# A change to a kernel

A Trainium2 kernel in raw Bass. Each change is traced through the code before it is run; then its result is given, and at the end why.

## The inputs

From the reference program:

~~~python
D_MODEL = 1024
BATCH = 1
SEQ = 512
DEPTH = 2
CHUNK = 64
N_MIXERS = 4
GROUP_WIDTH = D_MODEL // N_MIXERS
MIX_WIDTH = N_MIXERS * GROUP_WIDTH
GM_HEADS = 4
GM_HEAD_DIM = GROUP_WIDTH // GM_HEADS
GM_BLOCK = 128
MLA_HEADS = 4
MLA_NOPE_DIM = 64
MLA_ROPE_DIM = 32
MLA_QK_DIM = MLA_NOPE_DIM + MLA_ROPE_DIM
MLA_V_DIM = GROUP_WIDTH // MLA_HEADS
MLA_Q_RANK = 192
MLA_KV_RANK = 128
ROPE_THETA = 10000.0
ATTN_BLOCK = 128
S5_GROUP = 16
S5_GROUPS = GROUP_WIDTH // S5_GROUP
S5_STATE = 64
S5_DT_MIN = 1e-3
S5_DT_MAX = 1e-1
HG_HEADS = 4
HG_DK = GROUP_WIDTH // HG_HEADS
HG_DV = GROUP_WIDTH // HG_HEADS
D_FF = 2816
CONV_W = 3
DN_ALPHA = (2 * DEPTH) ** 0.25
DN_BETA = (8 * DEPTH) ** -0.25
ADA_SCALE = 0.25
IN_SIZES = (GROUP_WIDTH, GROUP_WIDTH, MLA_Q_RANK, MLA_KV_RANK, MLA_ROPE_DIM,
            GROUP_WIDTH, GROUP_WIDTH, GROUP_WIDTH, GROUP_WIDTH, GROUP_WIDTH)
IN_COLS = sum(IN_SIZES)
IN_SPLITS = tuple(sum(IN_SIZES[:i + 1]) for i in range(len(IN_SIZES) - 1))
~~~

The reference program's inputs, by name, type and shape:

~~~text
x: float32 [1, 512, 1024]
c: float32 [1, 1024]
ln_in_g: float32 [1024]
ln_in_b: float32 [1024]
hg_lb_logits: float32 [2, 256]
w_ada: float32 [2, 1024, 6144]
b_ada: float32 [2, 6144]
w_in: float32 [2, 1024, 2144]
gm_ln_g: float32 [2, 256]
gm_ln_b: float32 [2, 256]
gm_ws: float32 [2, 4, 128, 128]
gm_bs: float32 [2, 4, 128]
mla_q_norm: float32 [2, 192]
mla_kv_norm: float32 [2, 128]
mla_w_uq: float32 [2, 192, 384]
mla_w_ukv: float32 [2, 128, 512]
s5_a_re: float32 [2, 16, 64]
s5_a_im: float32 [2, 16, 64]
s5_b_re: float32 [2, 16, 64, 16]
s5_b_im: float32 [2, 16, 64, 16]
s5_c_re: float32 [2, 16, 16, 64]
s5_c_im: float32 [2, 16, 16, 64]
s5_d: float32 [2, 256]
s5_log_step: float32 [2, 16]
s5_w_glu: float32 [2, 256, 256]
s5_b_glu: float32 [2, 256]
hg_norm_g: float32 [2, 256]
merge_g: float32 [2, 1024]
w_out: float32 [2, 1024, 1024]
ln1_g: float32 [2, 1024]
ln1_b: float32 [2, 1024]
w_up: float32 [2, 1024, 5632]
conv_w: float32 [2, 3, 5632]
conv_b: float32 [2, 5632]
w_down: float32 [2, 2816, 1024]
ln2_g: float32 [2, 1024]
ln2_b: float32 [2, 1024]
~~~

## The kernel

This version passes the check below. Parts that the changes do not touch are left out, as marked.

~~~python
from contextlib import ExitStack
# ... lines 2 to 7 stand in the diff
AX_X = mybir.AxisListType.X
P = 128
D = 1024
T = 512
L = 2
KD = D // P
NB = T // P
CHUNK = 64
NCH = T // CHUNK
# ... lines 17 to 25 left out
ST = 8
# ... lines 27 to 63 stand in the diff
      ("s5_cre", ST * 16), ("s5_cim", ST * 16), ("s5_sre", ST), ("s5_sim", ST), ("s5_sls", ST),
      ("s5_d", CT), ("w_glu", CT * GW), ("b_glu", CT), ("hg_lb", CT * L), ("hg_sel", CT * L), ("hg_g", CT),
# ... lines 66 to 72 stand in the diff
        at[name] = (o, n)
        o += n
    return at, o
# ... lines 76 to 96 stand in the diff
        g2p = sb("g2p", [P, KD])
# ... lines 98 to 104 stand in the diff
            a = taken[0] if at is None else at
            if at is None:
                taken[0] += n
            assert a + n <= SCRATCH, a + n
            return scr[:, a:a + n]
        def tiles(ap, n, w=T):
            return ap.rearrange("p (n w) -> p n w", w=w)
# ... lines 112 to 131 left out
        s50 = taken[0]
# ... lines 133 to 140 left out
        qe = tiles(carve(CT * T, s50 + 3 * CT * T), CT)
        pp = tiles(carve(2 * T, s50 + 8 * T), 2)
# ... lines 143 to 160 stand in the diff
                   "s5_y", "s5_gelu", "s5_glu", "s5_gate", "s5_done"),
            **sems("hg_f", "hg_lnf", "hg_b", "hg_arg", "hg_exp", "hg_ke", "hg_ktr", "hg_ktok", "hg_u", "hg_s", "hg_zero",
                   "hg_larg", "hg_lexp", "hg_lqk", "hg_lmm", "hg_lcp", "hg_omm", "hg_osq", "hg_done"),
            **sems("r_sq", "r_stat", "r_var", "r_sd", "r_diag", "r_bcast", "r_used"),
            **sems("q_mm", "q_out", "k_mm", "k_out", "v_mm", "v_out", "sc_mm", "sc_max", "sc_exp", "sc_norm", "pt_mm", "pt_out",
# ... lines 166 to 171 stand in the diff
            return pa[:, o + a:o + (w if n is None else a + n)]
# ... lines 173 to 175 left out
        def c_f(name, a=0, n=None):
            o, w = CF_AT[name]
            return cf[:, o + a:o + (w if n is None else a + n)]
        ident = c_f("ident")
        ones = c_f("ones")
# ... lines 181 to 187 left out
        def wait_apart(eng, s, value):
            eng.wait_ge(s, value)
            carry[eng]()
        class Chain:
            def __init__(self, eng, s, per_layer):
                self.eng, self.s, self.per, self.l, self.n, self.base = eng, s, per_layer, 0, 0, 0
            def post(self, ins):
                self.n += 1
                ins.then_inc(self.s, 1)
                return ins
            def settle(self):
                self.eng.wait_ge(self.s, self.l * self.per + (self.base + self.n))
# ... lines 200 to 206 left out
            def close(self, ins):
                assert self.per > self.n, self.n
# ... lines 209 to 240 stand in the diff
            sp.wait_ge(S["out_done"], 16)
        @block.tensor
        def _(pe):
            mm = nc.tensor.matmul
            carry[pe] = lambda: mm(banks[7][:, 63:64], ones, ones[:, 0:1], start=True, stop=True)
# ... lines 246 to 252 stand in the diff
                    for k in range(nk):
# ... lines 254 to 285 stand in the diff
                        pe.wait_ge(S["proj_out"], l * NPROJ + U1 + 1)
                    else:
                        pe.wait_ge(S["s5_pin"], l * ST + t)
# ... lines 289 to 301 left out
                for j in range(NPROJ):
# ... lines 303 to 323 left out
                    else:
                        for k in range(KD):
                            last = mm(bank[:, :], w[:, k, :], hm[:, k, :], start=(k == 0), stop=(k == KD - 1))
# ... lines 327 to 337 stand in the diff
                        s5_c(j - 6)
                pe.wait_ge(S["s5_gelu"], l * CT + CT)
                pe.wait_ge(S["proj_out"], l * NPROJ + NPROJ)
# ... lines 341 to 407 left out
                row_stats(qe[:, 0:1, :], 1, P, 76, ones[:, 0:1]).then_inc(S["r_stat"], 1)
                pe.wait_ge(S["r_diag"], l * 7 + 3)
# ... lines 410 to 416 stand in the diff
                    if h == 0:
# ... lines 418 to 486 left out
                for g in range(4):
                    last = row_stats(hm[:, 2 * g:2 * g + 2, :], 2, P, 96 + NB * g, ones[:, 0:1])
                last.then_inc(S["r_stat"], 1)
# ... lines 490 to 535 stand in the diff
            carry[v] = lambda: V.memset(idle_col(), 0.0)
            ch = Chain(v, S["dve_chain"], 1024)
            def norm(n):
                v.wait_ge(S["ln_stat"], n)
                mean, sq, var, rstd, mr = (st[:, 4 * i:4 * i + 4] for i in range(5))
                ch.post(V.tensor_scalar(mean, banks[7][:, 64:68], 1.0 / D, None, ALU.mult))
                ch.link(V.tensor_scalar(sq, banks[7][:, 68:72], 1.0 / D, 1e-5, ALU.mult, ALU.add))
                ch.link(V.tensor_tensor(var, mean, mean, ALU.mult))
                ch.link(V.tensor_tensor(var, sq, var, ALU.subtract))
                V.tensor_scalar(var, var, 1e-5, None, ALU.max).then_inc(S["ln_var"], 1)
                v.wait_ge(S["ln_sd"], n)
                ch.link(V.reciprocal(rstd, var))
                ch.link(V.tensor_tensor(mr, mean, rstd, ALU.mult))
                for b in range(NB):
                    ch.post(V.tensor_scalar(dg[:, 0, b * P:(b + 1) * P], ident, rstd[:, b:b + 1], None, ALU.mult))
                for b in range(NB):
                    ins = V.tensor_scalar(dg[:, 1, b * P:(b + 1) * P], ident, mr[:, b:b + 1], None, ALU.mult)
                ins.then_inc(S["ln_diag"], 1)
                v.wait_ge(S["ln_bcast"], n)
                for k in range(KD):
                    ch.post(V.tensor_tensor(xa[:, k, :], xa[:, k, :], banks[0][:, :], ALU.mult))
# ... lines 557 to 562 stand in the diff
                    .then_inc(S["r_var"], 1)
                v.wait_ge(S["r_sd"], n_sd)
                ch.link(V.reciprocal(st[:, dst:dst + width], st[:, dst:dst + width]))
            def diagonals(r, cols, last_inc):
                for b in range(NB):
                    ins = V.tensor_scalar(dg[:, r, b * P:(b + 1) * P], ident, st[:, cols[b]:cols[b] + 1], None, ALU.mult)
                if last_inc:
                    ins.then_inc(S["r_diag"], 1)
# ... lines 571 to 577 stand in the diff
            V.memset(small[:, 91:92], 0.0).then_inc(S["layer_done"], 1)
            with v.Fori(0, L) as l:
                ch.layer(l)
                v.wait_ge(S["ln_x"], (2 * l + 1) * KD)
                v.wait_ge(S["para_in"], 16 * l + 16)
                W = lambda i: sp_[:, i * P:(i + 1) * P]
# ... lines 584 to 628 left out
                        ch.post(V.tensor_scalar(bd[:, r, :, 64 * g:64 * g + 64], src, c_f("pair", g, 1), None, ALU.mult))
                for r, nm in ((0, "s5_cre"), (1, "s5_cim")):
                    src = p_a(nm).rearrange("p (s n) -> p s n", n=16)
# ... lines 632 to 640 left out
                for j in range(L):
                    ins = V.tensor_tensor(small[:, 46 + 2 * j:48 + 2 * j], lg[:, :, j], small[:, 44:46], ALU.subtract)
                ins.then_inc(S["s5_par"], 1)
# ... lines 644 to 646 left out
                ch.link(V.tensor_tensor(small[:, 52:54], small[:, 48:50], small[:, 50:52], ALU.mult))
# ... lines 648 to 655 stand in the diff
                    v.wait_ge(S["s5_b"], l * ST + t + 1)
                    v.wait_ge(S["s5_tab"], l * ST + t + 1)
                    if t:
                        v.wait_ge(S["s5_bp"], l * ST + t)
# ... lines 660 to 677 left out
                def s5_skip(c):
# ... lines 679 to 694 stand in the diff
                                ALU.mult).then_inc(S["ln_par"], 1)
                v.wait_ge(S["proj_out"], l * NPROJ + F1 + 1)
# ... lines 697 to 702 left out
                for c in range(CT):
                    ins = V.tensor_scalar(bc[:, c, :], bc[:, c, :], 2.0 ** -63, None, ALU.max)
# ... lines 705 to 863 left out
                for c in range(CT):
                    for b in range(NB):
                        cols = slice(b * P, (b + 1) * P)
# ... lines 867 to 869 left out
                for c in range(CT):
                    ins = V.tensor_tensor(ym[:, c, :], ym[:, c, :], kc[:, c, :], ALU.mult)
                    ins.then_inc(S["gm_done"], 1)
                rows_rstd(l * 3 + 3, l * 3 + 3, 96, 16, 1.0 / GW, 1e-6, 24)
                for g in range(4):
                    if g >= 2:
                        v.wait_ge(S["r_bcast"], l * 9 + 5 + g - 1)
                    diagonals(g % 2, [24 + 4 * g + b for b in range(NB)], True)
# ... lines 878 to 899 stand in the diff
                        m = i * 4 + r
                        v.wait_ge(S["up_tap"], l * (2 * KF) + i * 4 + r + 1)
                        dst, bank = cv[:, r, :], banks[2 + r]
                        V.scalar_tensor_tensor(dst[:, 1:T], bank[:, 0:T - 1], pb[:, bass.ds(m * 3 + (o + 1), 1)],
                                               dst[:, 1:T], ALU.mult, ALU.add).then_inc(S["up_mid"], 1)
                        v.wait_ge(S["up_mid"], l * (2 * KF) + i * 4 + (r + 1))
                        V.scalar_tensor_tensor(dst[:, 2:T], bank[:, 0:T - 2], pb[:, bass.ds(m * 3 + o, 1)],
                                               dst[:, 2:T], ALU.mult, ALU.add).then_inc(S["up_conv"], 1)
                        if r % 2:
# ... lines 909 to 917 stand in the diff
                ch.close(V.memset(idle_col(), 0.0))
        @block.scalar
        def _(a):
# ... lines 921 to 931 stand in the diff
                for k in range(KD):
                    a.wait_ge(S["ln_normed"], (n - 1) * KD + (k + 1))
# ... lines 934 to 942 stand in the diff
                a.wait_ge(S["para_in"], 16 * l + 16)
                A(W(0), p_a("s5_ls"), ACT.Exp)
                A(small[:, 24:32], p_a("s5_sls"), ACT.Exp).then_inc(S["s5_ang"], 1)
# ... lines 946 to 1046 left out
                a.wait_ge(S["gm_done"], l * CT + CT)
                A(hm[:, 0, :], ym[:, 0, :], ACT.Square)
# ... lines 1049 to 1056 stand in the diff
                        m = i * 4 + r
                        a.wait_ge(S["up_h"], l * KF + i * 2 + (r // 2 + 1))
                        wait_apart(a, S["up_mm"], l * (2 * KF) + i * 4 + r + 1)
                        A(cv[:, r, :], banks[2 + r][:, :], ACT.Identity, scale=pb[:, bass.ds(m * 3 + (o + 2), 1)],
                          bias=pb[:, bass.ds(m + ob, 1)]).then_inc(S["up_tap"], 1)
# ... lines 1062 to 1068 stand in the diff
            G = nc.gpsimd
            carry[g] = lambda: G.tensor_tensor(idle_col(), c_f("half_pi"), c_f("half_pi"), ALU.add)
            g.wait_ge(S["const_in"], 16)
# ... lines 1072 to 1079 left out
            with g.Fori(0, L) as l:
# ... lines 1081 to 1102 left out
                for t in range(ST + 1):
                    if t < ST:
                        add_in(t)
                    if t:
# ... lines 1107 to 1113 stand in the diff
    import concourse.bacc as _bacc
    from concourse.bass_utils import run_bass_kernel_spmd as _run
    a = {k: np.asarray(v) for k, v in inputs.items()}
    def cols(v):
        return np.swapaxes(v.reshape(*v.shape[:-1], -1, P), -1, -2)
    def chunks(w, nk=KD):
        n = w.shape[2] // P
        return w.reshape(L, nk, P, n, P).transpose(0, 3, 2, 1, 4)
# ... lines 1122 to 1125 left out
    krs = np.concatenate([kr[:, :, ROPE // 2:], kr[:, :, :ROPE // 2]], 2)
# ... lines 1127 to 1133 stand in the diff
        return out
# ... lines 1135 to 1167 left out
    pack = lambda names: np.concatenate([par[n].reshape(L, P, w) for n, w in names], 2)
# ... lines 1169 to 1176 left out
    const = {
        "rope_c": rc, "rope_s": rs, "iota": np.tile(t, (P, 1)), "reset": np.tile(t % CHUNK != 0, (P, 1)),
        "ident": np.eye(P), "ones": np.ones((P, P)), "head": head, "nhead": 0.0 - head,
        "pair": np.stack([(p // 16) % 2 == g for g in range(2)], 1), "half_pi": np.full((P, 1), 1.5707963),
        "mask_q": np.tile(p < CHUNK, (P, 1)), "mask_k": np.tile(np.where(p >= CHUNK, NEG, 0.0), (P, 1)),
    }
    s_, t_ = p[:, None], p[None, :]
# ... lines 1184 to 1195 stand in the diff
    for n, v in arrays.items():
# ... lines 1197 to 1200 left out
        args.append(nc.dram_tensor(f"in_{n}", v.shape, mybir.dt.from_np(v.dtype), kind="ExternalInput").ap())
    args.append(nc.dram_tensor("out_0", (P, KD, T), F32, kind="ExternalOutput").ap())
# ... lines 1203 to 1206 left out
~~~

## The check

Each version is built for the chip and then run in the instruction-level simulator with its race detector on. The run must end, and the outputs must be finite and agree with the reference within bounds. A version can fail by a data race, a semaphore race, a deadlock, NaN or inf, wrong values, a read of memory that it has not written, or a refusal by the build. The simulator fills memory that was never written with NaN and refuses most reads of bytes that still belong to an earlier tile.

## Change 1, to the kernel above

~~~diff
--- before.py
+++ after.py
@@ -2,6 +2,7 @@
 import concourse.bass as bass
 from concourse import mybir
 F32 = mybir.dt.float32
+F32R = mybir.dt.float32r
 I32 = mybir.dt.int32
 ALU = mybir.AluOpType
 ACT = mybir.ActivationFunctionType
@@ -27,37 +28,38 @@
 DFF = 2816
 KF = DFF // P
 NP2 = KF // 2
-DK = KF // 2
 ALPHA = (2 * L) ** 0.25
 SCALE = float(QK) ** -0.5
 LEVELS = [32, 16, 8, 4, 2, 1]
 NEG = -1.0e30
 MAGIC = 12582912.0
 TWO_PI = 6.283185
-MOD_A, MOD_B, MOD_C = 16, 24, 8
 (U0, U1, F0, F1, Q0, Q1, I0, I1, G0, G1, CKV, CQ0, CQ1, AV0, AV1, AU0, AU1) = range(17)
 NPROJ = 17
-def chunk_order():
-    order = [("ada", j) for j in range(MOD_A)]
-    b = MOD_A
-    for j in range(NPROJ):
-        order.append(("win", j))
-        for _ in range(2 if j < MOD_B - NPROJ else 1):
-            order.append(("ada", b))
-            b += 1
-    order += [("out", m) for m in range(KD)]
-    order += [("ada", b + m) for m in range(MOD_C)]
-    order += [("up", m) for m in range(2 * KF)]
-    order += [("down", m) for m in range(2 * KD)]
-    return order
-ORDER = chunk_order()
+ORDER = [("win", j) for j in range(NPROJ)] + [("out", m) for m in range(KD)] + \
+    [("up", m) for m in range(2 * KF)] + [("down", k) for k in range(KF)]
 POS = {c: n for n, c in enumerate(ORDER)}
 RING = 4
+AHEAD = RING - 1
+SLOT = KD * P
 NCHUNK = len(ORDER)
 NVIRT = -(-NCHUNK // RING) * RING
 SLOT_TOTAL = [len(range(s, NCHUNK, RING)) for s in range(RING)]
-SCRATCH = 26000
-SLOT = DK * P
+FIRST_OUT, FIRST_UP, FIRST_DOWN = POS[("out", 0)], POS[("up", 0)], POS[("down", 0)]
+NSPLIT = NCHUNK - FIRST_OUT
+SCRATCH = 24064
+MOD_L = 48
+MOD_PRE = MOD_BODY = L * MOD_L // (L + 1)
+MOD_EARLY = 8
+ARING = 2
+assert MOD_PRE * (L + 1) == L * MOD_L and MOD_PRE % ARING == 0
+DOWN_DONE = [KD - 1] + list(range(KD - 1))
+def mods_after(j):
+    if j < MOD_EARLY // 2:
+        return range(2 * j, 2 * j + 2)
+    if 6 <= j < 6 + ST:
+        return range(MOD_EARLY + 3 * (j - 6), MOD_EARLY + 3 * (j - 5))
+    return range(0)
 PA = [("b_ada", 48), ("gm_g", GW), ("gm_b", GW), ("gm_ws", HEADS * P), ("gm_bs", CT * P),
       ("q_norm", 2), ("kv_norm", 1), ("w_uq", 2 * HEADS * QK), ("w_uqs", 2 * HEADS * ROPE), ("w_ukv", 2 * GW),
       ("s5_are", CT * 64), ("s5_aim", CT * 64), ("s5_ls", CT * 64), ("s5_bre", CT * 64), ("s5_bim", CT * 64),
@@ -66,7 +68,7 @@
       ("merge", KD), ("ln1_g", KD), ("ln1_b", KD)]
 PB = [("conv_w", 3 * 2 * KF), ("conv_b", 2 * KF), ("ln2_g", KD), ("ln2_b", KD), ("ln2_a", 1)]
 CF = [("rope_c", T), ("rope_s", T), ("iota", T), ("reset", T), ("ident", P), ("ones", P), ("head", 2), ("nhead", 2),
-      ("pair", 2), ("half_pi", 1), ("mask_q", P), ("mask_k", P), ("levels", 7 * P), ("c", KD), ("lng", KD), ("lnb", KD)]
+      ("pair", 2), ("half_pi", 1), ("mask_q", P), ("mask_k", P), ("levels", 7 * P), ("lng", KD), ("lnb", KD)]
 def offsets(pack):
     at, o = {}, 0
     for name, n in pack:
@@ -76,21 +78,27 @@
 PA_AT, PA_N = offsets(PA)
 PB_AT, PB_N = offsets(PB)
 CF_AT, CF_N = offsets(CF)
-def trunk(nc, x, consts, par_a, par_b, w_ada, w_in, w_out, w_up, w_down, out):
+def trunk(nc, x, consts, c_row, par_a, par_b, w_ada, w_in, w_out, w_up, w_down, out):
     ctx = ExitStack()
     with ctx:
         def sb(name, shape, dt=F32):
             return ctx.enter_context(nc.sbuf_tensor(name, shape, dt))
         banks = [ctx.enter_context(nc.psum_tensor(f"bank{i}", [P, T], F32)) for i in range(8)]
+        def twins(name, shape):
+            with nc.sbuf_tensor(name, shape, F32) as plain:
+                pass
+            return plain, sb(name + "_r", shape, F32R)
         xa = sb("xa", [P, KD, T])
-        hm = sb("hm", [P, KD, T])
-        ym = sb("ym", [P, KD, T])
-        ring = sb("ring", [P, RING, SLOT])
+        hm, hm_r = twins("hm", [P, KD, T])
+        ym, ym_r = twins("ym", [P, KD, T])
+        ring, ring_r = twins("ring", [P, RING, SLOT])
+        ada = sb("ada", [P, ARING, D])
+        silu_c = sb("silu_c", [P, D])
+        mods = sb("mods", [P, L * MOD_L])
         pa = sb("pa", [P, PA_N])
         pb = sb("pb", [P, PB_N])
         cf = sb("cf", [P, CF_N])
-        silu_c = sb("silu_c", [P, KD])
-        mod = sb("mod", [P, 48])
+        mod = sb("mod", [P, 40])
         s1c = sb("s1c", [P, KD])
         s2c = sb("s2c", [P, KD])
         g1p = sb("g1p", [P, KD])
@@ -98,7 +106,7 @@
         ga = sb("ga", [P, 2, KD])
         st = sb("st", [P, 64])
         small = sb("small", [P, 96])
-        scr = sb("scr", [P, SCRATCH])
+        scr, scr_r = twins("scr", [P, SCRATCH])
         idle = sb("idle", [P, 128])
         taken = [0]
         def carve(n, at=None):
@@ -143,18 +151,25 @@
         qk2 = tiles(carve(2 * T, s50 + 12 * T), 2)
         bd = carve(2 * CT * P).rearrange("p (r c n) -> p r c n", r=2, n=P)
         cbd = carve(2 * ST * 32).rearrange("p (r s n) -> p r s n", r=2, n=32)
-        sp_ = carve(12 * P)
+        sp_ = carve(12 * P, s50 + 6 * T)
         dg = tiles(carve(2 * T), 2)
+        yh = tiles(scr_r[:, 0:KD * T], KD)
+        wh0 = KF * T
+        wh = tiles(scr_r[:, wh0:wh0 + RING * SLOT], RING, SLOT)
         hf = tiles(carve(KF * T, 0), KF)
-        cv = tiles(carve(6 * T, KF * T), 6)
-        assert (KF + 6) * T <= taken[0] - 2 * T
+        cv0 = wh0 + RING * SLOT
+        cv = tiles(carve(6 * T, cv0), 6)
+        hs0 = cv0 + 6 * T
+        hs = tiles(scr_r[:, hs0:hs0 + 4 * T], 4)
+        assert hs0 + 4 * T <= taken[0] - 2 * T and taken[0] == SCRATCH
         def sems(*names):
             return {n: ctx.enter_context(nc.semaphore(n)) for n in names}
+        ada_in = [ctx.enter_context(nc.semaphore(f"ada_in{i}")) for i in range(ARING)]
         landed = [ctx.enter_context(nc.semaphore(f"landed{i}")) for i in range(RING)]
         S = {
-            **sems("const_in", "para_in", "parb_in", "x_in", "chunk_used", "layer_done", "mixers_done", "out_done"),
+            **sems("const_in", "para_in", "parb_in", "x_in", "chunk_used", "c_in", "layer_done", "mixers_done", "out_done"),
             **sems("dve_chain", "act_chain", "pool_chain"),
-            **sems("silu_ready", "mod_a", "mod_b", "mod_c", "mod_ready", "ln_par", "ln_sq", "ln_stat", "ln_var", "ln_sd",
+            **sems("silu_ready", "ada_used", "mod_ready", "ln_par", "ln_sq", "ln_stat", "ln_var", "ln_sd",
                    "ln_diag", "ln_bcast", "ln_normed", "ln_x", "h_ready", "resid_mm", "resid"),
             **sems("proj_mm", "proj_out"),
             **sems("s5_ang", "s5_trig", "s5_par", "s5_turn", "s5_tab", "s5_b", "s5_pin", "s5_bp", "s5_pout", "s5_h", "s5_c",
@@ -166,6 +181,7 @@
                    "pv_mm", "mla_done"),
             **sems("gm_var", "gm_sd", "gm_vn", "gm_mm", "gm_done"),
             **sems("up_mm", "up_tap", "up_mid", "up_conv", "up_silu", "up_h"),
+            **sems("w_hi", "w_lo", "y_out", "y_hi", "y_lo", "h_hi", "h_lo", "f_hi", "f_lo", "down_mm"),
         }
         def p_a(name, a=0, n=None):
             o, w = PA_AT[name]
@@ -209,32 +225,38 @@
                 ins.then_inc(self.s, self.per - self.n)
         @block.sync
         def _(sp):
+            sp.dma_start(silu_c[:, :], c_row).then_inc(S["c_in"], 16)
             sp.dma_start(cf[:, :], consts).then_inc(S["const_in"], 16)
             sp.dma_start(xa[:, :, :], x).then_inc(S["x_in"], 16)
+            for i in range(MOD_PRE):
+                if i >= ARING:
+                    sp.wait_ge(S["ada_used"], i - ARING + 1)
+                sp.dma_start(ada[:, i % ARING, :], w_ada[0, i]).then_inc(ada_in[i % ARING], 16)
             with sp.Fori(0, L) as l:
                 sp.wait_ge(S["mixers_done"], l + 1)
                 sp.dma_start(pa[:, :], par_a[l]).then_inc(S["para_in"], 16)
                 def load(n):
                     kind, j = ORDER[n]
                     sp.wait_ge(S["chunk_used"], l * NVIRT + (n + 1))
-                    src = {"ada": w_ada, "win": w_in, "out": w_out, "up": w_up, "down": w_down}[kind]
-                    w = SLOT if kind == "down" else KD * P
-                    sp.dma_start(ring[:, n % RING, 0:w], src[l, j]).then_inc(landed[n % RING], 16)
-                first_up = POS[("up", 0)]
-                for n in range(first_up):
+                    src = {"win": w_in, "out": w_out, "up": w_up, "down": w_down}[kind]
+                    sp.dma_start(ring[:, n % RING, :], src[l, j]).then_inc(landed[n % RING], 16)
+                for n in range(FIRST_UP):
                     load(n)
-                    if n == MOD_A + 4:
+                    if n == 4:
                         sp.wait_ge(S["layer_done"], l + 1)
                         sp.dma_start(pb[:, :], par_b[l]).then_inc(S["parb_in"], 16)
-                used0 = sp.snap(l * NVIRT + (first_up + 1))
+                    for i in mods_after(n):
+                        sp.wait_ge(S["ada_used"], l * MOD_BODY + (MOD_PRE + i - ARING + 1))
+                        sp.dma_start(ada[:, i % ARING, :], w_ada[l + 1, i]).then_inc(ada_in[i % ARING], 16)
+                used0 = sp.snap(l * NVIRT + (FIRST_UP + 1))
                 with sp.Fori(0, NP2) as i:
                     used = sp.snap(used0 + i * 4)
                     need = [used] + [sp.snap(used + r) for r in range(1, 4)]
                     for r in range(4):
-                        n = first_up + r
+                        n = FIRST_UP + r
                         sp.wait_ge(S["chunk_used"], need[r])
-                        sp.dma_start(ring[:, n % RING, 0:KD * P], w_up[l, i * 4 + r]).then_inc(landed[n % RING], 16)
-                for n in range(POS[("down", 0)], NCHUNK):
+                        sp.dma_start(ring[:, n % RING, :], w_up[l, i * 4 + r]).then_inc(landed[n % RING], 16)
+                for n in range(FIRST_DOWN, NCHUNK):
                     load(n)
             sp.wait_ge(S["ln_x"], (2 * L + 1) * KD)
             sp.dma_start(out, xa[:, :, :]).then_inc(S["out_done"], 16)
@@ -246,7 +268,13 @@
             def chunk(l, n):
                 need = l * (16 * SLOT_TOTAL[n % RING]) + 16 * (n // RING + 1)
                 pe.wait_ge(landed[n % RING], need)
-                return ring[:, n % RING, 0:SLOT].rearrange("p (k m) -> p k m", m=P)
+                return ring[:, n % RING, :].rearrange("p (k m) -> p k m", m=P)
+            def parts(n):
+                return [a[:, n % RING, :].rearrange("p (k m) -> p k m", m=P) for a in (wh, ring_r)]
+            def thrice(dst, w_hi, w_lo, x_hi, x_lo, start, stop):
+                first = mm(dst, w_hi, x_hi, start=start, stop=False)
+                mm(dst, w_lo, x_hi, start=False, stop=False)
+                return first, mm(dst, w_hi, x_lo, start=False, stop=stop)
             def row_stats(src, nk, rows, col, rhs):
                 w = rhs.shape[-1]
                 for b in range(NB):
@@ -254,32 +282,27 @@
                         last = mm(banks[7][:, col + w * b:col + w * (b + 1)], src[0:rows, k, b * P:(b + 1) * P],
                                   rhs, start=(k == 0), stop=(k == nk - 1))
                 return last
-            def norm(n):
-                pe.wait_ge(S["ln_sq"], n * KD)
-                row_stats(xa, KD, P, 64, ones[:, 0:1])
-                row_stats(hm, KD, P, 68, ones[:, 0:1]).then_inc(S["ln_stat"], 1)
+            def norm_stats(before, n, k):
+                pe.wait_ge(S["ln_sq"], before * KD + (n + 1))
+                for src, col in ((xa, 64), (hm, 68)):
+                    for b in range(NB):
+                        last = mm(banks[7][:, col + b:col + b + 1], src[:, k, b * P:(b + 1) * P], ones[:, 0:1],
+                                  start=(n == 0 and col + b == 64), stop=(n == KD - 1), skip_group_check=True)
+                if n == KD - 1:
+                    last.then_inc(S["ln_stat"], 1)
+            def norm_spread(n):
                 pe.wait_ge(S["ln_diag"], n)
                 for r in range(2):
                     last = mm(banks[r][:, :], ones, dg[:, r, :], start=True, stop=True)
                 last.then_inc(S["ln_bcast"], 1)
-            def mod_cols(l, j0, j1, bank=7):
-                for j in range(j0, j1):
-                    w = chunk(l, POS[("ada", j)])
-                    for k in range(KD):
-                        last = mm(banks[bank][:, j:j + 1], w[:, k, :], silu_c[:, k:k + 1],
-                                  start=(k == 0), stop=(k == KD - 1))
-                        if k == 0:
-                            last.then_inc(S["chunk_used"], 1)
-                return last
             pe.wait_ge(S["const_in"], 16)
             mm(banks[7][:, 63:64], ones, ones[:, 0:1], start=True, stop=True).then_inc(S["chunk_used"], RING - 1)
-            norm(1)
-            pe.wait_ge(S["silu_ready"], 1)
+            for k in range(KD):
+                norm_stats(0, k, k)
+            norm_spread(1)
             with pe.Fori(0, L) as l:
-                mod_cols(l, 0, MOD_A).then_inc(S["mod_a"], 1)
                 for k in range(KD):
                     pe.wait_ge(S["h_ready"], (2 * l) * KD + (k + 1))
-                b_next = MOD_A
                 def s5_b(t):
                     if t == 0:
                         pe.wait_ge(S["s5_par"], 1 + l)
@@ -327,11 +350,6 @@
                             if k == 0:
                                 last.then_inc(S["chunk_used"], 1)
                     last.then_inc(S["proj_mm"], 1)
-                    n_b = 2 if j < MOD_B - NPROJ else 1
-                    last = mod_cols(l, b_next, b_next + n_b)
-                    if j == NPROJ - 1:
-                        last.then_inc(S["mod_b"], 1)
-                    b_next += n_b
                     if 3 <= j < 3 + ST:
                         s5_b(j - 3)
                     if 6 <= j < 6 + ST:
@@ -410,7 +428,7 @@
                 for r in range(2):
                     last = mm(banks[2 + r][:, :], ones, dg[:, r, :], start=True, stop=True)
                 last.then_inc(S["r_bcast"], 1)
-                pe.wait_ge(S["r_used"], l * 2 + 1)
+                pe.wait_ge(S["r_used"], l + 1)
                 wq = p_a("w_uq").rearrange("p (k h m) -> p k h m", k=2, m=QK)
                 ws = p_a("w_uqs").rearrange("p (k h m) -> p k h m", k=2, m=ROPE)
                 for h in range(HEADS):
@@ -490,46 +508,62 @@
                 for g in range(4):
                     pe.wait_ge(S["r_diag"], l * 7 + 4 + g)
                     mm(banks[g][:, :], ones, dg[:, g % 2, :], start=True, stop=True).then_inc(S["r_bcast"], 1)
-                pe.wait_ge(S["r_used"], l * 2 + 2)
                 for m in range(KD):
-                    w = chunk(l, POS[("out", m)])
+                    w_hi, w_lo = parts(FIRST_OUT + m)
+                    pe.wait_ge(S["w_lo"], l * NSPLIT + (m + 1))
                     if m >= 4:
                         pe.wait_ge(S["resid"], (2 * l) * KD + m - 3)
                     for k in range(KD):
-                        last = mm(banks[m % 4][:, :], w[:, k, :], ym[:, k, :], start=(k == 0), stop=(k == KD - 1))
+                        if m == 0:
+                            pe.wait_ge(S["y_lo"], l * KD + (k + 1))
+                        first, last = thrice(banks[m % 4][:, :], w_hi[:, k, :], w_lo[:, k, :], yh[:, k, :],
+                                             ym_r[:, k, :], k == 0, k == KD - 1)
                         if k == 0:
-                            last.then_inc(S["chunk_used"], 1)
+                            first.then_inc(S["chunk_used"], 1)
                     last.then_inc(S["resid_mm"], 1)
-                mod_cols(l, MOD_A + MOD_B, 48, bank=6).then_inc(S["mod_c"], 1)
-                norm(2 * l + 2)
-                wait_apart(pe, S["h_ready"], (2 * l + 1) * KD + KD)
-                first_up = POS[("up", 0)]
+                    if m >= 2:
+                        norm_stats(2 * l + 1, m - 2, m - 2)
+                for k in range(KD - 2, KD):
+                    norm_stats(2 * l + 1, k, k)
+                norm_spread(2 * l + 2)
+                wait_apart(pe, S["h_lo"], l * KD + KD)
                 with pe.Fori(0, NP2) as i:
                     for r in range(4):
-                        n = first_up + r
-                        pe.wait_ge(landed[n % RING],
-                                   l * (16 * SLOT_TOTAL[n % RING]) + i * 16 + 16 * (n // RING + 1))
-                        w = ring[:, n % RING, 0:KD * P].rearrange("p (k m) -> p k m", m=P)
-                        pe.wait_ge(S["up_conv"], l * (2 * KF) + i * 4 + r + 1)
+                        w_hi, w_lo = parts(FIRST_UP + r)
+                        pe.wait_ge(S["w_lo"], l * NSPLIT + i * 4 + (FIRST_UP - FIRST_OUT + r + 1))
+                        pe.wait_ge(S["up_conv"], l * (2 * KF) + i * 4 + (r + 1))
                         for k in range(KD):
-                            last = mm(banks[2 + r][:, :], w[:, k, :], hm[:, k, :], start=(k == 0), stop=(k == KD - 1))
+                            first, last = thrice(banks[2 + r][:, :], w_hi[:, k, :], w_lo[:, k, :], ym_r[:, k, :],
+                                                 hm_r[:, k, :], k == 0, k == KD - 1)
                             if k == 0:
-                                last.then_inc(S["chunk_used"], 1)
+                                first.then_inc(S["chunk_used"], 1)
                         last.then_inc(S["up_mm"], 1)
-                pe.wait_ge(S["up_h"], l * KF + KF + 2)
-                for m in range(KD):
-                    for half in range(2):
-                        w = chunk(l, POS[("down", 2 * m + half)])
-                        if half == 0 and m >= 2:
-                            pe.wait_ge(S["resid"], (2 * l + 1) * KD + m - 1)
-                        for k in range(DK):
-                            last = mm(banks[m % 2][:, :], w[:, k, :], hf[:, half * DK + k, :],
-                                      start=(half == 0 and k == 0), stop=(half == 1 and k == DK - 1))
-                            if k == 0:
-                                last.then_inc(S["chunk_used"], 1)
-                    last.then_inc(S["resid_mm"], 1)
+                def down(k, slot, half, f_need, w_need):
+                    pe.wait_ge(S["f_lo"], f_need)
+                    pe.wait_ge(S["w_lo"], w_need)
+                    w_hi, w_lo = parts(slot)
+                    for m in (DOWN_DONE if k == KF - 1 else range(KD)):
+                        first, last = thrice(banks[m][:, :], w_hi[:, m, :], w_lo[:, m, :], hs[:, half, :],
+                                             hs[:, 2 + half, :], k == 0, k == KF - 1)
+                        if m == (KD - 1 if k == KF - 1 else 0):
+                            first.then_inc(S["chunk_used"], 1)
+                        if k == KF - 1:
+                            last.then_inc(S["resid_mm"], 1)
+                    if k < KF - 1:
+                        last.then_inc(S["down_mm"], 1)
+                w_down0 = FIRST_DOWN - FIRST_OUT
+                pe.wait_ge(S["up_conv"], l * (2 * KF) + (2 * KF + 4))
+                down(0, FIRST_DOWN, 0, l * KF + 1, l * NSPLIT + (w_down0 + 1))
+                with pe.Fori(0, KF // 4) as i:
+                    for r in range(4):
+                        down(1 + r, FIRST_DOWN + 1 + r, (1 + r) % 2, l * KF + i * 4 + (r + 2),
+                             l * NSPLIT + i * 4 + (w_down0 + r + 2))
+                down(KF - 1, NCHUNK - 1, (KF - 1) % 2, l * KF + KF, l * NSPLIT + NSPLIT)
+                pe.wait_ge(S["ln_sq"], (2 * l + 2) * KD + 1)
                 mm(banks[7][:, 63:64], ones, ones[:, 0:1], start=True, stop=True).then_inc(S["chunk_used"], NVIRT - NCHUNK)
-                norm(2 * l + 3)
+                for n, k in enumerate(DOWN_DONE):
+                    norm_stats(2 * l + 2, n, k)
+                norm_spread(2 * l + 3)
         @block.vector
         def _(v):
             V = nc.vector
@@ -557,6 +591,17 @@
                 ch.settle()
                 for k in range(KD):
                     V.tensor_tensor(xa[:, k, :], xa[:, k, :], banks[1][:, :], ALU.subtract).then_inc(S["ln_normed"], 1)
+            def modulation(f, dst):
+                slot = f % ARING
+                v.wait_ge(ada_in[slot], 16 * (f // ARING + 1))
+                V.scalar_tensor_tensor(ada[:, slot, :], ada[:, slot, :], 1.0, silu_c[:, :], ALU.mult, ALU.mult,
+                                       accum_out=dst).then_inc(S["ada_used"], 1)
+            def modulation_body(l, i):
+                slot = i % ARING
+                v.wait_ge(ada_in[slot], l * (16 * MOD_BODY // ARING) + 16 * ((MOD_PRE + i) // ARING + 1))
+                V.scalar_tensor_tensor(ada[:, slot, :], ada[:, slot, :], 1.0, silu_c[:, :], ALU.mult, ALU.mult,
+                                       accum_out=mods[:, bass.ds(l * MOD_BODY + (MOD_PRE + i), 1)])\
+                    .then_inc(S["ada_used"], 1)
             def rows_rstd(n_stat, n_sd, cols, width, inv_n, eps, dst):
                 v.wait_ge(S["r_stat"], n_stat)
                 V.tensor_scalar(st[:, dst:dst + width], banks[7][:, cols:cols + width], inv_n, eps, ALU.mult, ALU.add)\
@@ -571,7 +616,12 @@
             v.wait_ge(S["const_in"], 16)
             V.tensor_scalar(ga[:, :, :], c_f("lng", 0, 2 * KD).rearrange("p (a b) -> p a b", a=2), ALPHA, None, ALU.mult)\
                 .then_inc(S["ln_par"], 1)
+            v.wait_ge(S["silu_ready"], 1)
+            for i in range(2 * KD):
+                modulation(i, mods[:, i:i + 1])
             norm(1)
+            for i in range(2 * KD, MOD_PRE):
+                modulation(i, mods[:, i:i + 1])
             V.memset(small[:, 88:89], 0.0).then_inc(S["up_conv"], 4)
             V.memset(small[:, 89:90], 0.0).then_inc(S["up_h"], 2)
             V.memset(small[:, 90:91], 0.0).then_inc(S["mixers_done"], 1)
@@ -648,8 +698,8 @@
                 sel = p_a("hg_sel").rearrange("p (c j) -> p c j", j=L)
                 ch.link(V.tensor_tensor(lb, small[:, 52:54], sel[:, :, 1], ALU.mult))
                 ch.link(V.tensor_scalar(omlb, lb, -1.0, 1.0, ALU.mult, ALU.add))
-                v.wait_ge(S["mod_a"], l + 1)
-                ch.post(V.tensor_tensor(mod[:, 0:16], banks[7][:, 0:16], p_a("b_ada", 0, 16), ALU.add))
+                v.wait_ge(S["ada_used"], l * MOD_BODY + MOD_PRE)
+                ch.post(V.tensor_tensor(mod[:, 0:16], mods[:, bass.ds(l * MOD_L, 16)], p_a("b_ada", 0, 16), ALU.add))
                 ch.settle()
                 V.tensor_scalar(s1c[:, :], mod[:, 8:16], 1.0, 1.0 / ALPHA, ALU.add, ALU.mult).then_inc(S["mod_ready"], 1)
                 def s5_in(t):
@@ -679,16 +729,22 @@
                     v.wait_ge(S["s5_c"], l * ST + 4 * c + 4)
                     V.scalar_tensor_tensor(ym[:, 4 + c, :], ym[:, 4 + c, :], p_a("s5_d", c, 1), banks[4 + c][:, :],
                                            ALU.mult, ALU.add).then_inc(S["s5_y"], 1)
+                for i in range(MOD_EARLY):
+                    modulation_body(l, i)
                 for t in range(ST + 1):
                     if t < ST:
                         s5_in(t)
+                        for i in range(3):
+                            modulation_body(l, MOD_EARLY + 3 * t + i)
                     if t:
                         s5_out(t - 1)
                 s5_skip(0)
                 s5_skip(1)
-                v.wait_ge(S["mod_b"], l + 1)
-                ch.post(V.tensor_tensor(mod[:, 16:40], banks[7][:, 16:40], p_a("b_ada", 16, 24), ALU.add))
-                ch.settle()
+                v.wait_ge(S["ada_used"], l * MOD_BODY + (MOD_PRE + MOD_BODY))
+                ch.post(V.tensor_tensor(mod[:, 16:40], mods[:, bass.ds(l * MOD_L + 16, 24)], p_a("b_ada", 16, 24), ALU.add))
+                ch.post(V.tensor_tensor(g2p[:, :], mods[:, bass.ds(l * MOD_L + 40, 8)], p_a("b_ada", 40, 8), ALU.add))
+                ch.settle()
+                ch.post(V.tensor_scalar(g2p[:, :], g2p[:, :], 1.0, None, ALU.add))
                 ch.post(V.tensor_scalar(g1p[:, :], mod[:, 16:24], 1.0, None, ALU.add))
                 V.tensor_scalar(s2c[:, :], mod[:, 32:40], 1.0, 1.0 / ALPHA, ALU.add, ALU.mult).then_inc(S["mod_ready"], 1)
                 V.tensor_scalar(ga[:, :, :], p_a("ln1_g", 0, 2 * KD).rearrange("p (a b) -> p a b", a=2), ALPHA, None,
@@ -878,22 +934,32 @@
                 for g in range(4):
                     v.wait_ge(S["r_bcast"], l * 9 + 5 + g + 1)
                     for c in range(2):
-                        ins = V.scalar_tensor_tensor(ym[:, 2 * g + c, :], ym[:, 2 * g + c, :], p_a("merge", 2 * g + c, 1),
-                                                     banks[g][:, :], ALU.mult, ALU.mult)
-                ins.then_inc(S["r_used"], 1)
+                        V.scalar_tensor_tensor(ym[:, 2 * g + c, :], ym[:, 2 * g + c, :], p_a("merge", 2 * g + c, 1),
+                                               banks[g][:, :], ALU.mult, ALU.mult).then_inc(S["y_out"], 1)
+                for k in range(KD):
+                    v.wait_ge(S["y_hi"], l * KD + (k + 1))
+                    V.tensor_tensor(ym_r[:, k, :], ym[:, k, :], yh[:, k, :].bitcast(F32), ALU.subtract)\
+                        .then_inc(S["y_lo"], 1)
                 for m in range(KD):
                     v.wait_ge(S["resid_mm"], (2 * l) * KD + m + 1)
                     V.scalar_tensor_tensor(xa[:, m, :], banks[m % 4][:, :], g1p[:, m:m + 1], xa[:, m, :], ALU.mult, ALU.add)\
                         .then_inc(S["resid"], 1)
-                v.wait_ge(S["mod_c"], l + 1)
-                ch.post(V.tensor_tensor(mod[:, 40:48], banks[6][:, 40:48], p_a("b_ada", 40, 8), ALU.add))
-                ch.settle()
-                V.tensor_scalar(g2p[:, :], mod[:, 40:48], 1.0, None, ALU.add).then_inc(S["mixers_done"], 1)
+                V.memset(small[:, 90:91], 0.0).then_inc(S["mixers_done"], 1)
                 norm(2 * l + 2)
                 v.wait_ge(S["parb_in"], 16 * l + 16)
                 v.wait_ge(S["ln_x"], (2 * l + 2) * KD)
                 V.tensor_scalar(ga[:, :, :], p_b("ln2_g", 0, 2 * KD).rearrange("p (a b) -> p a b", a=2), p_b("ln2_a"),
                                 None, ALU.mult).then_inc(S["ln_par"], 1)
+                for k in range(KD):
+                    v.wait_ge(S["h_ready"], (2 * l + 1) * KD + (k + 1))
+                    V.tensor_copy(ym_r[:, k, :], hm[:, k, :]).then_inc(S["h_hi"], 1)
+                    if k:
+                        v.wait_ge(S["h_hi"], l * KD + k)
+                        V.tensor_tensor(hm_r[:, k - 1, :], hm[:, k - 1, :], ym_r[:, k - 1, :].bitcast(F32), ALU.subtract)\
+                            .then_inc(S["h_lo"], 1)
+                v.wait_ge(S["h_hi"], l * KD + KD)
+                V.tensor_tensor(hm_r[:, KD - 1, :], hm[:, KD - 1, :], ym_r[:, KD - 1, :].bitcast(F32), ALU.subtract)\
+                    .then_inc(S["h_lo"], 1)
                 with v.Fori(0, NP2) as i:
                     o = PB_AT["conv_w"][0]
                     for r in range(4):
@@ -909,9 +975,18 @@
                             v.wait_ge(S["up_silu"], l * KF + i * 2 + (r // 2 + 1))
                             V.tensor_tensor(hf[:, bass.ds(i * 2 + r // 2, 1), :].rearrange("p a t -> p (a t)"),
                                             cv[:, r - 1, :], cv[:, 4 + r // 2, :], ALU.mult).then_inc(S["up_h"], 1)
-                for m in range(KD):
-                    v.wait_ge(S["resid_mm"], (2 * l + 1) * KD + m + 1)
-                    V.scalar_tensor_tensor(xa[:, m, :], banks[m % 2][:, :], g2p[:, m:m + 1], xa[:, m, :], ALU.mult, ALU.add)\
+                def inner_low(half, tile, need):
+                    v.wait_ge(S["f_hi"], need)
+                    V.tensor_tensor(hs[:, 2 + half, :], tile, hs[:, half, :].bitcast(F32), ALU.subtract).then_inc(S["f_lo"], 1)
+                inner_low(0, hf[:, 0, :], l * KF + 1)
+                with v.Fori(0, KF // 4) as i:
+                    for r in range(4):
+                        inner_low((1 + r) % 2, hf[:, bass.ds(i * 4 + (1 + r), 1), :].rearrange("p a t -> p (a t)"),
+                                  l * KF + i * 4 + (r + 2))
+                inner_low((KF - 1) % 2, hf[:, KF - 1, :], l * KF + KF)
+                for n, m in enumerate(DOWN_DONE):
+                    v.wait_ge(S["resid_mm"], (2 * l + 1) * KD + (n + 1))
+                    V.scalar_tensor_tensor(xa[:, m, :], banks[m][:, :], g2p[:, m:m + 1], xa[:, m, :], ALU.mult, ALU.add)\
                         .then_inc(S["resid"], 1)
                 norm(2 * l + 3)
                 V.memset(small[:, 94:95], 0.0).then_inc(S["layer_done"], 1)
@@ -921,11 +996,11 @@
             A = nc.scalar.activation
             carry[a] = lambda: A(idle_col(), c_f("half_pi"), ACT.Identity)
             ch = Chain(a, S["act_chain"], 256)
-            def norm(n, sources):
-                for k in range(KD):
-                    if sources is not None:
-                        a.wait_ge(S["resid"], sources + (k + 1))
-                    A(hm[:, k, :], xa[:, k, :], ACT.Square).then_inc(S["ln_sq"], 1)
+            def norm_square(before, n, k):
+                if before is not None:
+                    a.wait_ge(S["resid"], before + (n + 1))
+                A(hm[:, k, :], xa[:, k, :], ACT.Square).then_inc(S["ln_sq"], 1)
+            def norm(n):
                 a.wait_ge(S["ln_var"], n)
                 A(st[:, 8:12], st[:, 8:12], ACT.Sqrt).then_inc(S["ln_sd"], 1)
                 a.wait_ge(S["ln_par"], n)
@@ -934,9 +1009,16 @@
                     A(xa[:, k, :], xa[:, k, :], ACT.Identity, scale=ga[:, 0, k:k + 1], bias=ga[:, 1, k:k + 1])\
                         .then_inc(S["ln_x"], 1)
             a.wait_ge(S["const_in"], 16)
-            A(silu_c[:, :], c_f("c"), ACT.Silu).then_inc(S["silu_ready"], 1)
+            a.wait_ge(S["c_in"], 16)
+            A(silu_c[:, :], silu_c[:, :], ACT.Silu).then_inc(S["silu_ready"], 1)
             a.wait_ge(S["x_in"], 16)
-            norm(1, None)
+            for k in range(KD):
+                norm_square(None, k, k)
+            norm(1)
+            def weights_high(l, q):
+                n = FIRST_OUT + q
+                a.wait_ge(landed[n % RING], l * (16 * SLOT_TOTAL[n % RING]) + 16 * (n // RING + 1))
+                A(wh[:, n % RING, :], ring[:, n % RING, :], ACT.Identity).then_inc(S["w_hi"], 1)
             with a.Fori(0, L) as l:
                 ch.layer(l)
                 W = lambda i: sp_[:, i * P:(i + 1) * P]
@@ -1049,8 +1131,15 @@
                 A(hm[:, 1, :], ym[:, 1, :], ACT.Square).then_inc(S["r_sq"], 1)
                 a.wait_ge(S["r_var"], l * 3 + 3)
                 A(st[:, 24:40], st[:, 24:40], ACT.Sqrt).then_inc(S["r_sd"], 1)
-                a.wait_ge(S["r_used"], l * 2 + 2)
-                norm(2 * l + 2, (2 * l) * KD)
+                for q in range(AHEAD):
+                    weights_high(l, q)
+                for k in range(KD):
+                    a.wait_ge(S["y_out"], l * KD + (k + 1))
+                    A(yh[:, k, :], ym[:, k, :], ACT.Identity).then_inc(S["y_hi"], 1)
+                for m in range(KD):
+                    weights_high(l, AHEAD + m)
+                    norm_square((2 * l) * KD, m, m)
+                norm(2 * l + 2)
                 o, ob = PB_AT["conv_w"][0], PB_AT["conv_b"][0]
                 with a.Fori(0, NP2) as i:
                     for r in range(4):
@@ -1062,7 +1151,32 @@
                         if r % 2:
                             a.wait_ge(S["up_conv"], l * (2 * KF) + i * 4 + r + 1 + 4)
                             A(cv[:, 4 + r // 2, :], cv[:, r, :], ACT.Silu).then_inc(S["up_silu"], 1)
-                norm(2 * l + 3, (2 * l + 1) * KD)
+                        n = FIRST_UP + AHEAD + r
+                        a.wait_ge(landed[n % RING], l * (16 * SLOT_TOTAL[n % RING]) + i * 16 + 16 * (n // RING + 1))
+                        A(wh[:, n % RING, :], ring[:, n % RING, :], ACT.Identity).then_inc(S["w_hi"], 1)
+                def inner_high(half, tile, need):
+                    if need is not None:
+                        wait_apart(a, S["down_mm"], need)
+                    A(hs[:, half, :], tile, ACT.Identity).then_inc(S["f_hi"], 1)
+                w_down0 = FIRST_DOWN - FIRST_OUT
+                wait_apart(a, S["up_h"], l * KF + (KF + 2))
+                inner_high(0, hf[:, 0, :], None)
+                inner_high(1, hf[:, 1, :], None)
+                with a.Fori(0, KF // 4 - 1) as i:
+                    for r in range(4):
+                        n = FIRST_DOWN + AHEAD + r
+                        inner_high(r % 2, hf[:, bass.ds(i * 4 + (2 + r), 1), :].rearrange("p a t -> p (a t)"),
+                                   l * (KF - 1) + i * 4 + (r + 1))
+                        a.wait_ge(landed[n % RING], l * (16 * SLOT_TOTAL[n % RING]) + i * 16 + 16 * (n // RING + 1))
+                        A(wh[:, n % RING, :], ring[:, n % RING, :], ACT.Identity).then_inc(S["w_hi"], 1)
+                done = KF // 4 * 4 - 4 + 2
+                for k in range(done, KF):
+                    inner_high(k % 2, hf[:, k, :], l * (KF - 1) + (k - 1))
+                    if k - 2 + AHEAD < KF:
+                        weights_high(l, w_down0 + k - 2 + AHEAD)
+                for n, k in enumerate(DOWN_DONE):
+                    norm_square((2 * l + 1) * KD, n, k)
+                norm(2 * l + 3)
                 ch.close(A(idle_col(), c_f("half_pi"), ACT.Identity))
         @block.gpsimd
         def _(g):
@@ -1107,7 +1221,19 @@
                         add_out(t - 1)
                 G.memset(att[:, :, :], 0.0)
                 G.memset(sbd[:, :, :], 0.0).then_inc(S["hg_zero"], 1)
+                def weights_low(n, need):
+                    g.wait_ge(S["w_hi"], need)
+                    G.tensor_tensor(ring_r[:, n % RING, :], ring[:, n % RING, :], wh[:, n % RING, :].bitcast(F32), ALU.subtract)\
+                        .then_inc(S["w_lo"], 1)
+                for q in range(KD + AHEAD):
+                    weights_low(FIRST_OUT + q, l * NSPLIT + (q + 1))
                 modulate(l, 1, s2c, mod[:, 24:32])
+                q0 = KD + AHEAD
+                with g.Fori(0, (NSPLIT - q0) // 4) as i:
+                    for r in range(4):
+                        weights_low(FIRST_OUT + q0 + r, l * NSPLIT + i * 4 + (q0 + r + 1))
+                for q in range(q0 + (NSPLIT - q0) // 4 * 4, NSPLIT):
+                    weights_low(FIRST_OUT + q, l * NSPLIT + (q + 1))
                 ch.close(G.memset(idle_col(), 0.0))
 def kernel(**inputs):
     import numpy as np
@@ -1127,7 +1253,6 @@
     win = np.concatenate([cu, df, dq, di, dg, ckv, cq[:, :, :QH], kr, cq[:, :, QH:], krs, av, au], 2)
     up = a["w_up"].reshape(L, D, 2, KF, P).transpose(0, 1, 3, 2, 4).reshape(L, D, 2 * DFF)
     pairs = lambda v: v.reshape(*v.shape[:-1], 2, KF, P).swapaxes(-3, -2).reshape(*v.shape[:-1], 2 * DFF)
-    down = a["w_down"].reshape(L, 2, DK, P, KD, P).transpose(0, 4, 1, 3, 2, 5)
     def pad(v):
         out = np.zeros((L, P, v.shape[2]), np.float32)
         out[:, :v.shape[1]] = v
@@ -1184,12 +1309,13 @@
     const["levels"] = np.stack([(s_ // (2 * w) == t_ // (2 * w)) & (s_ % (2 * w) < w) & (t_ % (2 * w) >= w)
                                 for w in LEVELS] + [s_ == t_], 1)
     const = {k: v.astype(np.float32) for k, v in const.items()}
-    const.update(c=cols(a["c"][0]), lng=cols(a["ln_in_g"]), lnb=cols(a["ln_in_b"]))
+    const.update(lng=cols(a["ln_in_g"]), lnb=cols(a["ln_in_b"]))
     consts = np.concatenate([const[n].reshape(P, w) for n, w in CF], 1)
     arrays = {
         "x": np.swapaxes(a["x"][0].T.reshape(KD, P, T), 0, 1), "consts": consts,
-        "par_a": pack(PA), "par_b": pack(PB), "w_ada": chunks(a["w_ada"]), "w_in": chunks(win),
-        "w_out": chunks(a["w_out"]), "w_up": chunks(up), "w_down": down.reshape(L, 2 * KD, P, DK, P),
+        "c_row": np.broadcast_to(a["c"], (P, D)), "par_a": pack(PA), "par_b": pack(PB),
+        "w_ada": a["w_ada"].swapaxes(1, 2).reshape(L + 1, MOD_BODY, P, D), "w_in": chunks(win),
+        "w_out": chunks(a["w_out"]), "w_up": chunks(up), "w_down": a["w_down"].reshape(L, KF, P, D),
     }
     nc = _bacc.Bacc("TRN2", target_bir_lowering=False, num_devices=1)
     args = []
~~~

### Trace

1. Hunks in order.
- F32R is added.
- Constants: ORDER becomes 17 win + 8 out + 44 up + 22 down; SLOT is 1024, SCRATCH 24064; MOD_* and `mods_after` are new.
- `c` leaves CF.
- `twins` gives plain and F32R handles for hm, ym, ring, scr. `ada`, `silu_c` and `mods` are new or resized; `mod` shrinks to 40.
- `sp_` moves to s50+6T; yh, wh, cv, hs are views of scr.
- Semaphores are added.
- SP: ada loads and merged weight loads.
- PE: split-precision `thrice`, `norm_stats`, `norm_spread`, down over 8 banks.
- `r_used` drops to one per layer.
- DVE: modulation, y, h and f splits. ACT: high halves. Pool: low halves.
- Host: w_ada, w_down and c_row layouts.

2. Space. Growth and shrinkage in bytes per partition: xa, hm, ym, ring 65536; ada 8192; silu_c 4096; mods 384; scr 96256; pa 4337 words = 17348; pb 772; cf 3479 words = 13916; small tiles about 1504. Total is about 208004. The Trainium skill's SBUF page gives about 208 KiB usable. It fits by about 4,800 bytes, and the former version totals about 209316. PSUM stays at eight banks.

3. Scratch overlay. yh is words 0..4096, hf 0..11264, wh 11264..15360, cv 15360..18432, hs 18432..20480; dg starts at 24064-1024=23040. The assert `hs0 + 4 * T <= taken[0] - 2 * T` holds, given `taken[0] == SCRATCH`; 25600-1536=24064 suits the old 26000 bound. Does yh clash with hf? yh is last read by the out matmuls; hf is first written in the up loop, after `ln_x` and `h_lo`. Closed.

4. Twins. The plain context closes before `sb(name + "_r")` of equal size, so the same bytes are expected to be handed out; the allocator is not printed, and the size and order are all that can be checked. Every F32R matmul operand is written through an F32R view: wh, yh and hs high by ACT, ring_r by Pool, ym_r, hm_r and hs low by DVE. None of Pool's operands is PSUM.

5. Modulation counts. 96 columns are split 32+32+32. Layer 0 needs 0..47; the preamble gives 32, `ada_used` 64 after the body. Layer 1's first read waits `l * MOD_BODY + MOD_PRE` = 64, and columns 48..63 exist by then: exactly 16. Layer 1's second read waits 96. The host reshape (3, 32, P, D) keeps the flat order l*48+j. Slot waits: i=0 in layer 0 waits 16*17 on slot 0, after 16 preamble loads. Correct.

6. Can the ada loads jam SP ahead of the win loads? At n=1 SP waits 33, met by `modulation_body(l, 0)`, which printed code places before any `s5_in`. At n=6, i=10 needs 41, body 8, issued after `s5_in(0)`, which needs s5_b(0) at j=3; chunk 6 is already requested. At n=6+t, the last ada load needs body 8+3t, behind s5_in(t), i.e. projection t+3. PE's s5_c(0) at j=6 may need s5_out(0), behind bodies 11..13, loaded after load(7), which needs `chunk_used` 8, five uses, chunk 4 begun. PE has passed that. No cycle shows.

7. The `sp_` move. It covers s50+6T..9T, while qe covers 6T..8T and pp 8T..10T, and S5 tiles of left-out lines may lie there. W is written by ACT after `para_in`. Against the previous layer it is ordered: ACT has passed norm(2l+3). Within a layer, the carve lines and table writers are left out, so overlap with S5 working data cannot be decided. This stays an open risk.

8. Ring reuse. Load n waits chunk_used n+1; with 3 pre-counted, chunk n-3 has begun, so n-4, of the same slot, is finished; the TensorE page states that matmuls complete in program order. `first` is the k=0 or first-m matmul. Layer end: NVIRT 92, NCHUNK 91, dummy matmul adds 1; load(2) of the next layer waits 95, that is 3+91+1, so chunk 90 is done. wh slots follow the same fence through `landed`.

9. High/low counts. ACT makes 3+8+44+16+3 = 74 w_hi. Pool makes 11, then 15*4=60, then 3 = 74. The ACT up loop at i=10 handles chunks 68..71, the last up and downs 0..2; the down loop handles 3..18, the tail 19..21. ACT's up-loop fetch of 28+4i+r needs chunk 25+4i+r begun, and `up_mm` for it has just been waited. Out phase: ACT step m fetches q=3+m, needing PE at chunk m; PE's stats(m-2) need ACT step m-2, needing chunk m-2 begun. No cycle.

10. y split. DVE `y_out`, ACT yh then `y_hi`, DVE in-place subtract then `y_lo`, PE waits y_lo k+1 for each k at m=0. ACT's read of ym precedes the overwrite. ACT fills wh before y_out, but only after `gm_done` and `r_var` 3, whose statistics depend on all mixers. Closed by those waits.

11. h split. Copy into ym_r after `h_ready`; each subtract waits its own h_hi, hm is overwritten in place, PE waits h_lo 8. The out matmuls' reads of ym_r precede through resid and the norm.

12. Does bank 7 lose sums? `start=(n == 0 and col + b == 64)` clears the bank's bits once; later columns overwrite, then accumulate, as the PSUM page describes. No other bank-7 matmul is printed between the steps. In down, bank 7 holds m=7; DOWN_DONE finishes it first, and PE waits `ln_sq` (2l+2)*8+1, which follows DVE's read of bank 7, before the dummy. Banks 0 and 1 are reused by norm_spread only after `ln_diag`, behind all evacuations.

13. Down. Before k=0 PE waits up_conv 44l+48, all 44 plus the initial 4, so banks 2..5 are free. hs: k=2 waits down_mm 1, k=18 waits 17, k=21 waits 20; down_mm is 21 per layer. f_lo needs run 1, 2..21, 22. Slot 90%4=2 carries k=21. DVE's low half waits f_hi, itself behind down_mm k-1. Weights reshape (KF, P, D) matches `w_hi[:, m, :]`.

14. Removed waits. The second `r_used` guarded ym and hm: y_lo and resid replace it. mod_c's bank 6 read is gone; g2p is formed with `ch.settle()` between the sum and the +1. mixers_done follows the merge reads of pa through resid_mm. The single remaining r_used increment lies in a left-out line.

15. Weighing: no fault shows on the printed lines. The riskiest new access is the in-place `ring_r` subtract, closed by w_hi before and `w_lo` and chunk_used after. The undecided place is `sp_` over S5 scratch, where a race would arise. Forecast: the version passes.

Verdict before the run: it passes the check (chance of passing: 75 in 100).

### Result

The version passed the check.

## Why change 1 passed

A near version deadlocked:

~~~text
DeadlockException: Deadlock detected!
simulate(): machine quiescent with 9 timeline(s) still parked — deadlock:
  Core 0: PE waits for DVE, DVE waits for PE.
  The program has branches, so an instruction said to be still to come may never run.
  Core 0: PE is stuck at I-1655 (EventSemaphore, just before kernel.py:440): r_used (Sem176) is 2 and must be >= 3. DVE I-3944 (TensorScalarPtr, kernel.py:862) adds 1 on each pass of its loop, and DVE is stuck in that loop at I-3959.
[cut]
~~~

From that version to this one:

~~~diff
--- before.py
+++ after.py
@@ -429,5 +429,5 @@
                     last = mm(banks[2 + r][:, :], ones, dg[:, r, :], start=True, stop=True)
                 last.then_inc(S["r_bcast"], 1)
-                pe.wait_ge(S["r_used"], l * 2 + 1)
+                pe.wait_ge(S["r_used"], l + 1)
                 wq = p_a("w_uq").rearrange("p (k h m) -> p k h m", k=2, m=QK)
                 ws = p_a("w_uqs").rearrange("p (k h m) -> p k h m", k=2, m=ROPE)
~~~

The place that could most easily have broken is the rescaled wait on `r_used`. The change turns the merge block's last increment, `ins.then_inc(S["r_used"], 1)`, into eight `y_out` increments, and drops both second-per-layer waits, `l * 2 + 2` on PE and on ACT. One increment per layer is left, the DVE instruction that the near version's message names. So the count after layer l is l+1, and `pe.wait_ge(S["r_used"], l + 1)` asks for exactly that.

The near version kept `l * 2 + 1`. In layer 0 both forms ask for 1. In layer 1 the old form asks for 3 while the two layers can supply only 2: the message reads "r_used (Sem176) is 2 and must be >= 3". PE stops there, and DVE, in its loop, waits for PE.

The rule comes from the code: a wait's per-layer stride must equal the increments made per layer. The other rescaled counts hold too: 74 `w_hi` per layer against `NSPLIT`, 21 `down_mm` against `KF - 1`, and 32 modulations against `MOD_BODY`.

On a chip. No chip run of this version is shown, and a pass in the simulator leaves that open.

The trace in hindsight. Step 14 reached the deciding line, saying "The single remaining r_used increment lies in a left-out line", but did not set one increment per layer against the new stride; the near version's message supplies that increment. Step 6's "five uses, chunk 4 begun" is right, since three of the eight are pre-counted. Step 7 rested on left-out carve lines; the pass settles in the simulator that `sp_` meets no race there. Step 4 guessed at the allocator; the pass supports that twins share bytes.

To carry over. When a change removes one of several increments that a loop makes on a semaphore, recount the increments per pass and check the stride of every remaining wait on it, at the second pass as well as the first.
